# A change to a kernel

A Trainium2 kernel in Tile for eight cores. Each change is traced through the code before it is run; then its result is given, and at the end why.

## The inputs

From the reference program:

~~~python
D_MODEL = 2048
BATCH = 1
SEQ = 512
DEPTH = 1
CHUNK = 64
QBLOCK = 128
FOX_HEADS = 16
FOX_HEAD_DIM = 64
FOX_WIDTH = FOX_HEADS * FOX_HEAD_DIM
MLA_HEADS = 8
MLA_NOPE_DIM = 128
MLA_ROPE_DIM = 64
MLA_V_DIM = 128
MLA_Q_LORA = 512
MLA_KV_LORA = 256
MLA_QK_DIM = MLA_NOPE_DIM + MLA_ROPE_DIM
MLA_WIDTH = MLA_HEADS * MLA_V_DIM
ROPE_THETA = 10000.0
D_FF = 4 * D_MODEL
LN_EPS = 1e-5
RMS_EPS = 1e-6
N_ADA = 6
IN_SPLITS = (3 * FOX_WIDTH, FOX_HEADS, MLA_Q_LORA, MLA_KV_LORA, MLA_ROPE_DIM, D_MODEL, D_MODEL)
D_IN = sum(IN_SPLITS)
kernel_name = 'hybrid_fox_mla_sqrelu_block'
_drawn_inputs = setup_float32
def setup_float32(seed: int = 0) -> dict:
    key = jax.random.key(0)
    ks = jax.random.split(key, 24)
    beta = (8.0 * DEPTH) ** -0.25
    f32 = jnp.float32
    def nrm(k, shape, fan_in, mult=1.0):
        return jax.random.normal(k, shape, f32) * (fan_in ** -0.5) * mult
    def gain(k, shape):
        return 1.0 + 0.02 * jax.random.normal(k, shape, f32)
    def bias(k, shape):
        return 0.02 * jax.random.normal(k, shape, f32)
    return {
        'x': jax.random.normal(ks[0], (BATCH, SEQ, D_MODEL), f32),
        'c': jax.random.normal(ks[1], (BATCH, D_MODEL), f32),
        'w_ada': nrm(ks[2], (DEPTH, D_MODEL, N_ADA * D_MODEL), D_MODEL),
        'b_ada': bias(ks[3], (DEPTH, N_ADA * D_MODEL)),
        'w_in': nrm(ks[4], (DEPTH, D_MODEL, D_IN), D_MODEL),
        'b_forget': jax.random.uniform(ks[5], (DEPTH, FOX_HEADS), f32, minval=1.0, maxval=5.0),
        'g_q_norm': gain(ks[6], (DEPTH, MLA_Q_LORA)),
        'w_q_up': nrm(ks[7], (DEPTH, MLA_Q_LORA, MLA_HEADS * MLA_QK_DIM), MLA_Q_LORA),
        'g_kv_norm': gain(ks[8], (DEPTH, MLA_KV_LORA)),
        'w_kv_up': nrm(ks[9], (DEPTH, MLA_KV_LORA, MLA_HEADS * (MLA_NOPE_DIM + MLA_V_DIM)), MLA_KV_LORA),
        'w_branch_fox': nrm(ks[10], (DEPTH, FOX_WIDTH, D_MODEL), FOX_WIDTH),
        'w_branch_mla': nrm(ks[11], (DEPTH, MLA_WIDTH, D_MODEL), MLA_WIDTH),
        'w_out': nrm(ks[12], (DEPTH, D_MODEL, D_MODEL), D_MODEL, beta),
        'ln1_g': gain(ks[13], (DEPTH, D_MODEL)),
        'ln1_b': bias(ks[14], (DEPTH, D_MODEL)),
        'w_mlp_up': nrm(ks[15], (DEPTH, D_MODEL, D_FF), D_MODEL),
        'w_mlp_down': nrm(ks[16], (DEPTH, D_FF, D_MODEL), D_FF, beta),
        'ln2_g': gain(ks[17], (DEPTH, D_MODEL)),
        'ln2_b': bias(ks[18], (DEPTH, D_MODEL)),
    }
def setup_float32(seed=0):
    import zlib
    import numpy as np
    out = dict(_drawn_inputs(seed))
    spreads = {}
    factors = {'g_q_norm': 8.0,
     'w_q_up': 3.512,
     'g_kv_norm': 8.0,
     'ln1_g': 2.758,
     'ln1_b': 2.81,
     'ln2_g': 2.83,
     'ln2_b': 2.843}
    for name, (base, spread) in spreads.items():
        noise = np.random.default_rng([zlib.crc32(name.encode()), seed]).standard_normal(out[name].shape)
        drawn = base * np.exp(spread * noise) if base else spread * noise
        out[name] = __import__('jax').numpy.asarray(drawn.astype(out[name].dtype))
    for name, factor in factors.items():
        out[name] = (out[name] * factor).astype(out[name].dtype)
    return out
def setup_inputs():
    return {k: jnp.asarray(v).astype(jnp.bfloat16) for k, v in setup_float32(0).items()}
~~~

## The kernel

This version passes the check below.

~~~python
import math
import numpy as np
import ml_dtypes
from concourse import bass, mybir
F32 = mybir.dt.float32
BF = mybir.dt.bfloat16
ACT = mybir.ActivationFunctionType
ALU = mybir.AluOpType
AX = mybir.AxisListType
GROUPS = [list(range(8))]
ALL = ("core_a", "core_b", "hbm")
P = 128
D = 2048
S = 512
ALPHA = 2.0 ** 0.25
LN_EPS = 1e-5
RMS_EPS = 1e-6
CW = 106
MLA_SCALE = 192.0 ** -0.5
def input_shard_spec():
    return {
        "x": (None, None, ALL),
        "w_q_up": (None, None, ALL),
        "w_kv_up": (None, None, ALL),
        "w_branch_fox": (None, None, ALL),
        "w_branch_mla": (None, None, ALL),
        "w_out": (None, None, ALL),
        "w_mlp_up": (None, None, ALL),
        "w_mlp_down": (None, ALL, None),
        "ln1_g": (None, ALL),
        "ln1_b": (None, ALL),
        "ln2_g": (None, ALL),
        "ln2_b": (None, ALL),
    }
def _const_tables():
    bf = ml_dtypes.bfloat16
    ident = np.eye(P, dtype=np.float32)
    q = np.arange(P)[:, None]
    k = np.arange(P)[None, :]
    mask_f = np.where(k <= q, 0.0, -1e30)
    mask_m = np.where(k // 64 <= q // 64, 0.0, -1e30)
    g = CW * np.arange(8)[:, None] + np.arange(P)[None, :]
    valid = np.arange(P)[None, :] < CW
    isq = ((g >= 16) & (g < 528) & valid).astype(np.float32)
    iskv = ((g >= 528) & (g < 784) & valid).astype(np.float32)
    mats = [ident, mask_f, mask_m]
    selrot = np.zeros((P, P), np.float32)
    for i in range(64):
        p = 528 + 256 + i - 7 * CW
        selrot[p, i] = 1.0
        if i >= 32:
            selrot[p, 64 + i - 32] = -1.0
        else:
            selrot[p, 64 + i + 32] = 1.0
    fold = np.tile(np.eye(64, dtype=np.float32), (2, 2))
    mats += [selrot, fold]
    pos = np.arange(S, dtype=np.float32)
    inv = (10000.0 ** (-np.arange(0, 64, 2, dtype=np.float32) / 64)).astype(np.float32)
    ang = inv[:, None] * pos[None, :]
    cos = np.concatenate([np.cos(ang)] * 2, 0)
    sin = np.concatenate([np.sin(ang)] * 2, 0)
    return (
        np.ascontiguousarray(np.stack(mats, 1)).astype(bf),
        np.concatenate([cos, sin], 0).astype(bf),
        np.eye(16, dtype=np.float32),
        np.ascontiguousarray(np.stack([isq.T, iskv.T], 2)[:CW]).astype(bf),
        np.ones((8 * CW,), bf),
    )
def kernel(tc, ins, outs):
    nc = tc.nc
    mats_np, tabs_np, eye16_np, own_np, one_np = _const_tables()
    mats_d = nc.inline_tensor(mats_np, name="mats")
    tabs_d = nc.inline_tensor(tabs_np, name="tabs")
    eye_d = nc.inline_tensor(eye16_np, name="eye16")
    own_d = nc.inline_tensor(own_np, name="own")
    one_d = nc.inline_tensor(one_np, name="onevec")
    gcat = nc.dram_tensor("gcat", [8 * CW], BF)
    out = outs[0]
    with tc.sbuf_pool(name="main", bufs=1) as MP, tc.psum_pool(name="ps", bufs=1) as PS:
        def ring(shape, dtype, name):
            return MP.tile(shape, dtype, name=name, tag="w", bufs=20)
        def vring(shape, dtype, name):
            return MP.tile(shape, dtype, name=name, tag="v", bufs=7)
        def gbuf(name):
            return MP.tile([P, 8, 512], BF, name=name, tag="g8", bufs=4)
        def t(shape, dtype, name, bufs=1, tag=None):
            return MP.tile(shape, dtype, name=name, tag=tag or name, bufs=bufs)
        def f2(shape, dtype, name):
            return MP.tile(shape, dtype, name=name, tag="f2", bufs=8)
        def psA(shape, dtype=F32, name="psa"):
            return PS.tile(shape, dtype, name=name, tag="A", bufs=4)
        def psS(shape, dtype=F32, name="pss"):
            return PS.tile(shape, dtype, name=name, tag="S", bufs=2)
        def psT(shape, dtype=BF, name="pst"):
            return PS.tile(shape, dtype, name=name, tag="T", bufs=2)
        def exchange(dst, src, stream=None, **kw):
            with tc.collective(replica_groups=GROUPS, shared_outs=[dst], sems=1, stream=stream) as cc:
                (recv,) = cc.sems
                inc = cc.remote_dma_broadcast_einops(dst, src, remote_sem=recv, **kw)
                cc.wait_inc(recv, inc, acquire=[dst])
        mm = nc.tensor.matmul
        V = nc.vector
        A = nc.scalar
        GP = nc.gpsimd
        EN = mybir.EngineType
        A.preload_act_table_set("natural_log_exp_and_others")
        pid = nc.sync.partition_id()
        paced = []
        def wload(dst, src, eng=None):
            d = (eng or nc.sync).dma_start(out=dst, in_=src)
            depth = 4 if len(paced) < 5 else 3 if len(paced) < 12 else 2
            if len(paced) >= depth:
                tc.add_manual_dep(d.ins, paced[-depth].ins.name,
                                  mybir.DependencyInfo(mybir.DependencyClass.Sync, mybir.DependencyReason.DATA), reason="paced load")
            paced.append(d)
            return d
        def load_ada(v):
            tiles = []
            src = ins["w_ada"][0, :, bass.ds(pid * 256 + v * D, 256)].rearrange("(p k) c -> p k c", k=16)
            for h in range(2):
                a = ring([P, 8, 256], BF, f"ada{v}_{h}")
                wload(a[:], src[:, 8 * h:8 * h + 8, :])
                tiles.append(a)
            return tiles
        held = {}
        def hold(name, inst):
            tc.add_manual_dep(held[name].ins, inst.ins.name,
                              mybir.DependencyInfo(mybir.DependencyClass.Sync, mybir.DependencyReason.DATA), reason="exchanges first")
        def load_win(col, width, name):
            wt = ring([P, 16, width], BF, name)
            held[name] = wload(wt[:], ins["w_in"][0, :, bass.ds(col, width)].rearrange("(k p) c -> p k c", p=P))
            return wt
        ada = {}
        ms_region = tc.manual_schedule(engines={EN.SP, EN.PE, EN.DVE, EN.Activation})
        ms_region.__enter__()
        mats = t([P, 5, P], BF, "mats_sb")
        A.dma_start(out=mats[:, 0:1, :], in_=mats_d[:, 0:1, :])
        ident = mats[:, 0, :]
        xo = t([P, 4, 256], BF, "xo")
        A.dma_start(out=xo[:], in_=ins["x"][0].rearrange("(b p) d -> p b d", p=P))
        cT = t([P, 16], BF, "cT")
        A.dma_start(out=cT[:], in_=ins["c"][0, :].rearrange("(p k) -> p k", p=P))
        rows = t([8, 256], BF, "rows")
        GP.dma_start(out=gcat[0:16], in_=one_d[0:16])
        GP.dma_start(out=gcat[784:848], in_=one_d[784:848])
        GP.dma_start(out=gcat[16:528], in_=ins["g_q_norm"][0, :])
        GP.dma_start(out=gcat[528:784], in_=ins["g_kv_norm"][0, :])
        ada[1] = load_ada(1)
        nc.sync.dma_start(out=rows[0:6, :], in_=ins["b_ada"][0].rearrange("(v d) -> v d", v=6)[:, bass.ds(pid * 256, 256)])
        nc.sync.dma_start(out=rows[6:7, :], in_=ins["ln1_g"][:, :])
        nc.sync.dma_start(out=rows[7:8, :], in_=ins["ln1_b"][:, :])
        wc = load_win(pid * CW + 3072, CW, "wc")
        bfor = t([16, 1], BF, "bfor")
        nc.sync.dma_start(out=bfor[:], in_=ins["b_forget"][0, :].unsqueeze(1))
        own = t([CW, 1, 2], BF, "own")
        nc.sync.dma_start(out=own[:], in_=own_d[:, bass.ds(pid, 1), :])
        gown = t([CW, 1], BF, "gown")
        nc.sync.dma_start(out=gown[:], in_=gcat[bass.ds(pid * CW, CW)].unsqueeze(1))
        onehot = t([P, 2], F32, "onehot")
        nc.sync.dma_start(out=onehot[64:80, :], in_=eye_d[:, bass.ds(pid * 2, 2)])
        nc.sync.dma_start(out=onehot[96:112, :], in_=eye_d[:, bass.ds(pid * 2, 2)])
        whi = vring([P, 16, CW], BF, "whi")
        wlo = vring([P, 16, CW], BF, "wlo")
        wk = load_win(pid * P + 1024, P, "wk")
        ada[0] = load_ada(0)
        wq = load_win(pid * P, P, "wq")
        wv = load_win(pid * P + 2048, P, "wv")
        nc.sync.dma_start(out=mats[:, 1:5, :], in_=mats_d[:, 1:5, :])
        ones_bf = t([P, P], BF, "ones_bf")
        V.memset(ones_bf[:], 1.0)
        epsc = t([P, 4], F32, "epsc")
        V.memset(epsc[:, 0:2], 0.0)
        V.memset(epsc[:, 2:4], LN_EPS / ALPHA ** 2 * D / 8)
        ones_row = f2([P, S], F32, "ones_row")
        V.memset(ones_row[:], 1.0)
        qa = [t([112, S], BF, f"qa{h}") for h in range(2)]
        ka = [t([112, S], BF, f"ka{h}") for h in range(2)]
        for h in range(2):
            GP.memset(qa[h][64:96, :], 0.0)
            GP.memset(ka[h][64:96, :], 0.0)
        wqu = t([P, 5, 256], BF, "wqu")
        wkv = t([P, 4, 256], BF, "wkv")
        GP.memset(wqu[:, 0, :], 0.0)
        GP.memset(wkv[:, 0, :], 0.0)
        GP.memset(wkv[:, 3, :], 0.0)
        th = t([P, 16], F32, "th")
        A.activation(th[:], cT[:], ACT.Exp, scale=-1.0)
        sc = t([P, 16], F32, "sc")
        V.tensor_scalar(out=sc[:], in0=th[:], scalar1=1e30, scalar2=1.0, op0=ALU.min, op1=ALU.add)
        V.reciprocal(sc[:], sc[:])
        V.tensor_tensor(out=sc[:], in0=sc[:], in1=cT[:], op=ALU.mult)
        scb = t([P, 16, 2], BF, "scb")
        V.tensor_copy(scb[:, :, 0], sc[:])
        V.tensor_tensor(out=scb[:, :, 1], in0=sc[:], in1=scb[:, :, 0], op=ALU.subtract)
        xt = t([P, 2, S], BF, "xt")
        xps = []
        for j in range(2):
            xp = psT([P, S], BF, "xp")
            for b in range(4):
                nc.tensor.transpose(out=xp[:, b * P:(b + 1) * P], in_=xo[:, b, j * P:(j + 1) * P], identity=ident)
            xps.append(xp)
        def mod_mm(vs):
            ps = psS([P, len(vs), 2, 2], F32, "modp")
            for i, v in enumerate(vs):
                for j in range(2):
                    for k in range(16):
                        mm(ps[:, i, j, :], ada[v][k // 8][:, k % 8, j * P:(j + 1) * P], scb[:, k, :], start=k == 0, stop=k == 15)
            return ps
        def mod_sum(ps, vs, name):
            sums = t([P, len(vs), 2], F32, name)
            V.tensor_reduce(out=sums[:], in_=ps[:], axis=AX.X, op=ALU.add)
            return sums
        def mod_cols(vs, name):
            return mod_sum(mod_mm(vs), vs, name)
        warm = psA([P, S], name="warm")
        def keep_warm(n):
            for i in range(n):
                mm(warm[:], ident, xo[:, 0:2, :].rearrange("p b d -> p (b d)"), start=True, stop=True)
        keep_warm(4)
        def send_mod(v, name):
            mps = mod_cols((v,), f"mod{v}")
            ms = t([P, 2], F32, f"ms{v}")
            last = V.scalar_tensor_tensor(out=ms[:], in0=mps[:, 0, :], scalar=float(v), in1=vec[:, :, v], op0=ALU.add, op1=ALU.add)
            g = t([P, 8, 2], F32, f"mg{v}")
            exchange(g[:], ms[:], stream="st", repeat="R p f -> S p R f")
            return g, last
        vps = psS([P, 2, 8], BF, "vps")
        for j in range(2):
            nc.tensor.transpose(out=vps[:, j, :], in_=rows[:, j * P:(j + 1) * P], identity=mats[0:8, 0, 0:8])
        vec = t([P, 2, 8], F32, "vec")
        V.tensor_copy(vec[:], vps[:])
        mgs, last = send_mod(1, "scale")
        xT = [gbuf(f"xT{j}") for j in range(2)]
        for i, (j, ts) in enumerate([(0, slice(0, 256)), (0, slice(256, S)), (1, slice(0, S))]):
            last = V.tensor_copy(xt[:, j, ts], xps[j][:, ts])
            exchange(xT[j][:, :, ts], xt[:, j, ts], stream=("h0", "h1", "d0")[i], repeat="R p f -> S p R f")
        hold("wk", last)
        keep_warm(7)
        pcs = [psA([P, 256], name="pc") for _ in range(2)]
        DTS = [2 * r + j for j in range(2) for r in range(8)]
        def c_part(j, h):
            for q in range(2):
                for e, w in enumerate((whi, wlo)):
                    for r in range(4 * q, 4 * q + 4):
                        dt = 2 * r + j
                        mm(pcs[h][0:CW, :], w[:, dt, :], xT[j][:, r, 256 * h:256 * h + 256], start=e + dt == 0, stop=e == 1 and dt == 15)
        uT = [vring([P, 4, S], BF, f"uT{j}") for j in range(4)]
        def U(dt):
            return uT[2 * (dt % 2) + dt // 8][:, dt // 2 % 4, :]
        def make_u(j):
            for r in range(8):
                dt = 2 * r + j
                s1 = mgs[:, r, j:j + 1]
                s2 = mgh[:, r, j:j + 1]
                if r % 3 < 2 and r < 7:
                    V.tensor_scalar(out=U(dt), in0=xT[j][:, r, :], scalar1=s1, scalar2=s2, op0=ALU.mult, op1=ALU.add)
                else:
                    A.activation(U(dt), xT[j][:, r, :], ACT.Identity, bias=s2, scale=s1)
        wss = {}
        def scale_w(w, name, quads=((0, 0), (0, 1), (1, 0), (1, 1)), act=()):
            if name not in wss:
                wss[name] = ring([P, 16, P], BF, name)
            for j, q in quads:
                ds4 = slice(8 * q + j, 8 * q + 8, 2)
                if (j, q) in act:
                    for r in range(4 * q, 4 * q + 4):
                        A.activation(wss[name][:, 2 * r + j, :], w[:, 2 * r + j, :], ACT.Copy, scale=mgs[:, r, j:j + 1])
                else:
                    V.tensor_tensor(out=wss[name][:, ds4, :], in0=w[:, ds4, :],
                                    in1=mgs[:, 4 * q:4 * q + 4, j:j + 1].broadcast_to([P, 4, P]), op=ALU.mult)
        def kq_part(p, name, a=0, b=16):
            for i in range(a, b):
                dt = DTS[i]
                mm(p[:], wss[name][:, dt, :], xT[dt % 2][:, dt // 2, :], start=i == 0, stop=i == 15)
        def shift_bias(w, n, name):
            bp = psS([P, 2], F32, name + "p")
            for dt in range(16):
                mm(bp[0:n, :], w[:, dt, :], shl[:, dt // 2, dt % 2, :], start=dt == 0, stop=dt == 15)
            b = t([n, 1], F32, name)
            V.tensor_reduce(out=b[:], in_=bp[0:n, :], axis=AX.X, op=ALU.add)
            return b
        def w_hi(j, r):
            A.activation(whi[:, 2 * r + j, :], wc[:, 2 * r + j, :], ACT.Copy, scale=mgs[:, r, j:j + 1])
        def w_lo(j, r):
            dt = 2 * r + j
            V.scalar_tensor_tensor(out=wlo[:, dt, :], in0=wc[:, dt, :], scalar=mgs[:, r, j:j + 1], in1=whi[:, dt, :],
                                   op0=ALU.mult, op1=ALU.subtract)
        V.tensor_tensor(out=whi[:, 0:8:2, :], in0=wc[:, 0:8:2, :], in1=mgs[:, 0:4, 0:1].broadcast_to([P, 4, CW]), op=ALU.mult)
        for j in range(2):
            for r in range(8):
                if j or r > 3:
                    w_hi(j, r)
                w_lo(j, r)
        gof = t([CW, 1], F32, "gof")
        V.tensor_copy(gof[:], gown[:])
        for j in range(2):
            for h in range(2):
                c_part(j, h)
        scale_w(wk, "wks")
        pk = psA([P, S], name="pk")
        kq_part(pk, "wks", 0, 8)
        mgh, last = send_mod(0, "shift")
        kq_part(pk, "wks", 8, 16)
        shl = t([P, 8, 2, 2], BF, "shl")
        V.tensor_copy(shl[:, :, :, 0], mgh[:])
        V.tensor_tensor(out=shl[:, :, :, 1], in0=mgh[:], in1=shl[:, :, :, 0], op=ALU.subtract)
        scale_w(wq, "wqs", ((0, 0), (0, 1)), ((0, 1),))
        cb = shift_bias(wc, CW, "cb")
        cv = f2([CW, S], F32, "cv")
        chi = t([CW, S], BF, "cs")
        csq = f2([CW, S], BF, "csq")
        for h in range(2):
            hs = slice(256 * h, 256 * h + 256)
            V.tensor_scalar(out=cv[:, hs], in0=pcs[h][0:CW, :], scalar1=cb[:], scalar2=gof[:], op0=ALU.add, op1=ALU.mult)
            chi_op = A.copy(chi[:, hs], cv[:, hs])
        for h in range(2):
            hs = slice(256 * h, 256 * h + 256)
            A.activation(csq[:, hs], pcs[h][0:CW, :], ACT.Square, bias=cb[:])
        cgh = gbuf("cgh")
        cgl = gbuf("cgl")
        exchange(cgh[0:CW], chi[:], stream="h0", repeat="R p f -> S p R f")
        scale_w(wq, "wqs", ((1, 0), (1, 1)))
        kb = shift_bias(wk, P, "kb")
        pq = psA([P, S], name="pq")
        kq_part(pq, "wqs")
        rsp = psS([P, 4, 2], F32, "rsp")
        for b in range(4):
            mm(rsp[:, b, :], csq[:, b * P:(b + 1) * P], own[:, 0, :], start=True, stop=True)
        scale_w(wv, "wvs")
        rss = t([P, 8], F32, "rss")
        V.tensor_copy(rss[:], rsp[:].rearrange("p a b -> p (a b)"))
        rsg = t([P, 8, 8], F32, "rsg")
        exchange(rsg[:], rss[:], stream="st", repeat="R p f -> S p R f")
        qb = shift_bias(wq, P, "qb")
        V.tensor_scalar(out=qb[:], in0=qb[:], scalar1=0.125, scalar2=None, op0=ALU.mult)
        pv = psA([P, 4, P], name="pv")
        for b in range(4):
            for i, dt in enumerate(DTS):
                mm(pv[:, b, :], xT[dt % 2][:, dt // 2, b * P:(b + 1) * P], wss["wvs"][:, dt, :], start=i == 0, stop=i == 15)
        make_u(0)
        FG = slice(64, 80)
        nbf = t([16, 1], F32, "nbf")
        V.tensor_scalar(out=nbf[:], in0=bfor[:], scalar1=-1.0, scalar2=None, op0=ALU.mult)
        fy = f2([P, S], F32, "fy")
        V.tensor_scalar(out=fy[FG], in0=cgh[0:16, 0, :], scalar1=-1.0, scalar2=nbf[:], op0=ALU.mult, op1=ALU.add)
        fa = f2([P, S], F32, "fa")
        A.activation(fa[FG], fy[FG], ACT.Abs)
        A.activation(fa[FG], fa[FG], ACT.Exp, scale=-1.0)
        A.activation(fa[FG], fa[FG], ACT.Ln, bias=1.0)
        for h in range(2):
            V.tensor_scalar(out=ka[h][0:64, :], in0=pk[64 * h:64 * h + 64, :], scalar1=kb[64 * h:64 * h + 64, :], scalar2=None, op0=ALU.add)
        for h in range(2):
            A.activation(qa[h][0:64, :], pq[64 * h:64 * h + 64, :], ACT.Identity, bias=qb[64 * h:64 * h + 64, :], scale=0.125)
        make_u(1)
        V.scalar_tensor_tensor(out=fa[FG], in0=fy[FG], scalar=0.0, in1=fa[FG], op0=ALU.max, op1=ALU.add)
        fc = f2([P, S], F32, "fc")
        V.tensor_tensor_scan(out=fc[FG], data0=ones_row[FG], data1=fa[FG], initial=0.0, op0=ALU.mult, op1=ALU.add)
        V.tensor_copy(ka[0][FG, :], fc[FG])
        V.tensor_tensor(out=ka[0][96:112, :], in0=fc[FG], in1=ka[0][FG, :], op=ALU.subtract)
        V.tensor_copy(ka[1][FG, :], ka[0][FG, :])
        V.tensor_copy(ka[1][96:112, :], ka[0][96:112, :])
        clo = t([CW, S], BF, "rkv")
        V.tensor_tensor(out=clo[:], in0=cv[:], in1=chi[:], op=ALU.subtract)
        exchange(cgl[0:CW], clo[:], stream="h1", repeat="R p f -> S p R f")
        vb = shift_bias(wv, P, "vb")
        vf = t([P, 4, P], BF, "vf")
        V.tensor_copy(vf[:], pv[:])
        for h in range(2):
            for base in (64, 96):
                GP.tensor_copy(qa[h][base:base + 16, :], onehot[base:base + 16, h:h + 1].broadcast_to([16, S]))
        wg = []
        for s in range(2):
            src = ins["w_in"][0, :, bass.ds(pid * 256 + 3920 + s * D, 256)].rearrange("(k p) c -> p k c", p=P)
            for h in range(2):
                w = ring([P, 8, 256], BF, f"wg{s}_{h}")
                held[f"wg{s}_{h}"] = wload(w[:], src[:, 8 * h:8 * h + 8, :])
                wg.append(w)
            if s == 0:
                hold("wg0_0", chi_op)
                nc.sync.dma_start(out=wqu[16:CW, 0, 0:192], in_=ins["w_q_up"][0, 0:90, :])
                nc.sync.dma_start(out=wqu[0:CW, 1:4, 0:192], in_=ins["w_q_up"][0, 90:408, :].rearrange("(r p) c -> p r c", p=CW))
                nc.sync.dma_start(out=wqu[0:104, 4, 0:192], in_=ins["w_q_up"][0, 408:512, :])
                nc.sync.dma_start(out=wkv[104:CW, 0, :], in_=ins["w_kv_up"][0, 0:2, :])
                nc.sync.dma_start(out=wkv[0:CW, 1:3, :], in_=ins["w_kv_up"][0, 2:214, :].rearrange("(r p) c -> p r c", p=CW))
                nc.sync.dma_start(out=wkv[0:42, 3, :], in_=ins["w_kv_up"][0, 214:256, :])
                tabs = t([P, S], BF, "tabs_sb")
                nc.sync.dma_start(out=tabs[:], in_=tabs_d[:])
        bc4 = t([P, 4, 256], BF, "bc4")
        for i, nme in enumerate(("ln1_g", "ln1_b", "ln2_g", "ln2_b")):
            nc.sync.dma_start(out=bc4[:, i, :], in_=ins[nme][0, :].partition_broadcast(P))
        wbr = []
        for nme in ("w_branch_fox", "w_branch_mla"):
            w = ring([P, 8, 256], BF, nme)
            wload(w[:], ins[nme][0].rearrange("(k p) c -> p k c", p=P))
            wbr.append(w)
        wo = []
        for h in range(2):
            w = ring([P, 8, 256], BF, f"wo{h}")
            wload(w[:], ins["w_out"][0, h * 1024:(h + 1) * 1024, :].rearrange("(k p) c -> p k c", p=P))
            wo.append(w)
        for v in (2, 4, 3, 5):
            ada[v] = load_ada(v)
        w1 = []
        for h in range(8):
            w = ring([P, 2, 1024], BF, f"w1_{h}")
            held[f"w1_{h}"] = wload(w[:], ins["w_mlp_up"][0, h * 256:(h + 1) * 256, :].rearrange("(k p) c -> p k c", p=P))
            w1.append(w)
        w2 = []
        for h in range(8):
            w = ring([P, D], BF, f"w2_{h}")
            held[f"w2_{h}"] = wload(w[:], ins["w_mlp_down"][0, h * P:(h + 1) * P, :])
            w2.append(w)
        tg = [vring([P, 4, 256], F32, f"tg{h}") for h in range(2)]
        gps = {}
        def gates_mm(half, s, j, a=0, b=16):
            hs = slice(half * 256, half * 256 + 256)
            if j == 0 and a == 0:
                gps[half, s] = psA([P, 2, 256], name="gp")
            gp = gps[half, s]
            for dt in range(a, b):
                mm(gp[:, j, :], wg[2 * s + dt // 8][:, dt % 8, j * P:(j + 1) * P], U(dt)[:, hs],
                   start=dt == 0, stop=dt == 15)
        def gates_act(half, s):
            ge = f2([P, 2, 256], F32, "ge")
            A.activation(ge[:], gps[half, s][:], ACT.Exp, scale=-1.0)
            V.tensor_scalar(out=ge[:], in0=ge[:], scalar1=1e18, scalar2=None, op0=ALU.min)
            A.activation(ge[:], ge[:], ACT.Ln, bias=1.0)
            A.activation(tg[half][:, 2 * s:2 * s + 2, :], ge[:], ACT.Exp, scale=-1.0)
        def gates(half, s):
            gates_mm(half, s, 0)
            gates_mm(half, s, 1)
            gates_act(half, s)
        rtot = t([P, 4, 2], F32, "rtot")
        V.tensor_reduce(out=rtot[:].rearrange("p a b -> p (a b)"), in_=rsg[:].rearrange("p r f -> p f r"), axis=AX.X, op=ALU.add)
        V.tensor_scalar(out=rtot[:, :, 0], in0=rtot[:, :, 0], scalar1=1.0 / (512 * MLA_SCALE ** 2),
                        scalar2=RMS_EPS / MLA_SCALE ** 2, op0=ALU.mult, op1=ALU.add)
        V.tensor_scalar(out=rtot[:, :, 1], in0=rtot[:, :, 1], scalar1=1.0 / 256, scalar2=RMS_EPS, op0=ALU.mult, op1=ALU.add)
        rroot = t([P, 4, 2], F32, "rroot")
        A.activation(rroot[:], rtot[:], ACT.Ln)
        A.activation(rroot[:], rroot[:], ACT.Exp, scale=-0.5)
        rhl = [t([P, 4, 2], BF, f"rhl{e}") for e in range(2)]
        V.tensor_copy(rhl[0][:], rroot[:])
        V.tensor_tensor(out=rhl[1][:], in0=rroot[:], in1=rhl[0][:], op=ALU.subtract)
        for n, r0, r1 in ((CW, 0, 4), (104, 4, 5)):
            A.activation(wqu[0:n, r0:r1, 192:224], wqu[0:n, r0:r1, 160:192], ACT.Copy, scale=-1.0)
            A.copy(wqu[0:n, r0:r1, 224:256], wqu[0:n, r0:r1, 128:160])
        gates_mm(0, 0, 0)
        gates_mm(0, 0, 1)
        rbc = {}
        for i in (1, 0):
            rp = psA([P, S], name="rp")
            for b in range(4):
                for e in range(2):
                    mm(rp[:, b * P:(b + 1) * P], rhl[e][:, b, i:i + 1].broadcast_to([P, P]), ident, start=e == 0, stop=e == 1)
            rb = f2([P, S], F32, "rb")
            A.copy(rb[:], rp[:])
            rbc[i] = rb
        tabq = f2([P, S], F32, "tabq")
        def hilo(ps, scale_bc, name):
            full = f2([P, S], F32, name + "f")
            V.tensor_tensor(out=full[:], in0=ps[:], in1=scale_bc[:], op=ALU.mult)
            hi = t([P, S], BF, name)
            A.copy(hi[:], full[:])
            lo = t([P, S], BF, name + "l")
            V.tensor_tensor(out=lo[:], in0=full[:], in1=hi[:], op=ALU.subtract)
            return hi, lo
        mla = {}
        def fill_k():
            pkn = psA([P, S], name="pkn")
            for i, src in enumerate((cgh, cgl)):
                for r in range(4):
                    mm(pkn[:], wkv[0:CW, r, 0:P], src[0:CW, 4 + r, :], start=i + r == 0, stop=i * r == 3)
            V.tensor_tensor(out=tabq[:], in0=rbc[0][:], in1=tabs[:], op=ALU.mult)
            mla["k"] = hilo(pkn, rbc[1], "kn")
            gates_act(0, 0)
        def fill_q():
            pqn = psA([P, S], name="pqn")
            for i, src in enumerate((cgh, cgl)):
                for r in range(5):
                    n = 104 if r == 4 else CW
                    mm(pqn[:], wqu[0:n, r, 0:P], src[0:n, r, :], start=i + r == 0, stop=i * r == 4)
            mla["q"] = hilo(pqn, rbc[0], "qn")
        ybuf = [t([P, 2, 256], BF, f"y{h}") for h in range(2)]
        kr = t([P, S], BF, "kr")
        qr = t([P, S], BF, "qr")
        vm = t([P, 4, P], BF, "vm")
        def fill_kr():
            pra = psA([P, S], name="pra")
            mm(pra[:], mats[0:CW, 3, :], cgh[0:CW, 7, :], start=True, stop=True)
            krp = f2([P, S], BF, "krp")
            V.tensor_tensor(out=krp[:], in0=pra[:], in1=tabs[:], op=ALU.mult)
            return krp
        def fold_kr(krp):
            prb = psA([P, S], name="prb")
            mm(prb[:], mats[:, 4, :], krp[:], start=True, stop=True)
            A.copy(kr[:], prb[:])
        def fill_qr():
            pqr = psA([P, S], name="pqr")
            for r in range(5):
                n = 104 if r == 4 else CW
                mm(pqr[:], wqu[0:n, r, P:256], cgh[0:n, r, :], start=r == 0, stop=r == 4)
            V.tensor_tensor(out=qr[:], in0=pqr[:], in1=tabq[:], op=ALU.mult)
        def fill_vm():
            pvm = psA([P, 4, P], name="pvm")
            for b in range(4):
                for r in range(4):
                    mm(pvm[:, b, :], cgh[0:CW, 4 + r, b * P:(b + 1) * P], wkv[0:CW, r, P:256], start=r == 0, stop=r == 3)
            for b in range(4):
                A.activation(vm[:, b, :], pvm[:, b, :], ACT.Copy, scale=rroot[:, b, 1:2])
        g1h, s2p, gpr, bpr = [t([P, 2], F32, n) for n in ("g1h", "s2p", "gpr", "bpr")]
        def fill_gate1():
            mp2 = mod_cols((2,), "mod1")
            V.tensor_tensor(out=g1h[:], in0=mp2[:, 0, :], in1=vec[:, :, 2], op=ALU.add)
            V.tensor_scalar(out=g1h[:], in0=g1h[:], scalar1=1.0 / ALPHA, scalar2=None, op0=ALU.mult)
        mod2 = {}
        def mod2_mm(v):
            mod2[v] = mod_cols((v,), f"mod{v}")
        def mod2_g():
            V.scalar_tensor_tensor(out=s2p[:], in0=mod2[4][:, 0, :], scalar=1.0, in1=vec[:, :, 4], op0=ALU.add, op1=ALU.add)
            V.tensor_tensor(out=gpr[:], in0=vec[:, :, 6], in1=s2p[:], op=ALU.mult)
        def mod2_b():
            V.tensor_tensor(out=bpr[:], in0=mod2[3][:, 0, :], in1=vec[:, :, 3], op=ALU.add)
            V.tensor_tensor(out=s2p[:], in0=vec[:, :, 7], in1=s2p[:], op=ALU.mult)
            V.tensor_tensor(out=bpr[:], in0=bpr[:], in1=s2p[:], op=ALU.add)
        def att_s(kind, qi):
            w = (qi + 1) * P
            qs = slice(qi * P, qi * P + P)
            sp = psS([P, S], F32, "sp")
            if kind < 2:
                mm(sp[:, 0:w], qa[kind][:, qs], ka[kind][:, 0:w], start=True, stop=False)
                mm(sp[:, w - P:w], ident, mats[:, 1, :], start=False, stop=True)
            else:
                (kn, knl), (qn, qnl) = mla["k"], mla["q"]
                mm(sp[:, 0:w], qn[:, qs], kn[:, 0:w], start=True, stop=False)
                mm(sp[:, 0:w], qn[:, qs], knl[:, 0:w], start=False, stop=False)
                mm(sp[:, 0:w], qnl[:, qs], kn[:, 0:w], start=False, stop=False)
                mm(sp[:, 0:w], qr[:, qs], kr[:, 0:w], start=False, stop=False)
                mm(sp[:, w - P:w], ident, mats[:, 2, :], start=False, stop=True)
            nm = t([P, 1], F32, "nm", bufs=4)
            V.tensor_reduce(out=nm[:], in_=sp[:, 0:w], axis=AX.X, op=ALU.max, negate=True)
            pe = t([P, S], BF, "pe", bufs=4)
            sm = t([P, 1], F32, "sm", bufs=4)
            A.activation(pe[:, 0:w], sp[:, 0:w], ACT.Exp, bias=nm[:], accum_out=sm[:])
            return pe, sm
        def att_n(kind, qi, pe, sm):
            w = (qi + 1) * P
            rs = t([P, 1], F32, "rs", bufs=4)
            V.reciprocal(rs[:], sm[:])
            V.tensor_scalar(out=pe[:, 0:w], in0=pe[:, 0:w], scalar1=rs[:], scalar2=None, op0=ALU.mult)
        def att_t(kind, qi, pe, sm):
            pt = psT([P, 4, P], BF, "pt")
            for kb in range(qi + 1):
                nc.tensor.transpose(out=pt[:, kb, :], in_=pe[:, kb * P:(kb + 1) * P], identity=ident)
            pT = t([P, 4, P], BF, "pT", bufs=4)
            if kind == 2:
                A.copy(pT[:, 0:qi + 1, :], pt[:, 0:qi + 1, :])
            else:
                V.tensor_copy(pT[:, 0:qi + 1, :], pt[:, 0:qi + 1, :])
            return pT
        def att_v(kind, qi, half, pT):
            yp = psA([P, P], name="yp")
            vv = vf if kind < 2 else vm
            for kb in range(qi + 1):
                mm(yp[:], vv[:, kb, :], pT[:, kb, :], start=kb == 0, stop=kb == qi)
            o = slice((qi % 2) * P, (qi % 2) * P + P)
            if kind < 2:
                r = slice(64 * kind, 64 * kind + 64)
                V.tensor_scalar(out=ybuf[half][r, 0, o], in0=yp[r, :], scalar1=vb[r, :], scalar2=None, op0=ALU.add)
            else:
                A.copy(ybuf[half][:, 1, o], yp[:])
        mgb = []
        mts = {}
        bps = {}
        yg = []
        def branch_mm(half, s, j):
            if j == 0:
                bps[half, s] = psA([P, 2, 256], name="bp")
            for r in range(8):
                mm(bps[half, s][:, j, :], wbr[s][:, r, j * P:(j + 1) * P], yg[half][:, r, s * 256:s * 256 + 256], start=r == 0, stop=r == 7)
        def branch(half, s, done=False):
            if not done:
                branch_mm(half, s, 0)
                branch_mm(half, s, 1)
            bp = bps[half, s]
            mt = t([P, 2, 256], BF, f"mt{s}", tag="pT", bufs=4)
            V.tensor_tensor(out=mt[:], in0=bp[:], in1=tg[half][:, 2 * s:2 * s + 2, :], op=ALU.mult)
            mts[half, s] = mt
            if s == 1:
                ml = t([P, 2, 256], BF, "ml", tag=f"y{half}")
                last = V.tensor_tensor(out=ml[:], in0=mts[half, 0][:], in1=mt[:], op=ALU.add)
                hold(("w1_5", "w1_7")[half], last)
                g = gbuf(f"mgb{half}")
                mgb.append(g)
                exchange(g[:].rearrange("p r (t f) -> p r t f", t=2), ml[:], stream=f"h{half}", repeat="R p t f -> S p R t f")
        def send_y(half):
            g = gbuf(f"yg{half}")
            yg.append(g)
            exchange(g[:].rearrange("p r (t f) -> p r t f", t=2), ybuf[half][:], stream=f"h{half}",
                     repeat="R p t f -> S p R t f")
        units = [(k, 2 * h + q, h) for h in range(2) for ks in ((0, 1), (2,)) for q in range(2) for k in ks]
        fill = {1: [fill_k], 2: [fill_q, lambda: mla.update(kr=fill_kr())],
                3: [fill_qr, fill_vm, lambda: fold_kr(mla["kr"]), lambda: gates_mm(0, 1, 0)],
                4: [lambda: gates_mm(0, 1, 1, 0, 8)],
                5: [lambda: (gates_mm(0, 1, 1, 8, 16), gates_act(0, 1))],
                6: [lambda: gates_mm(1, 0, 0, 0, 8)], 7: [lambda: gates_mm(1, 0, 0, 8, 16)], 8: [fill_gate1],
                9: [lambda: gates_mm(1, 0, 1, 0, 8)], 10: [lambda: (gates_mm(1, 0, 1, 8, 16), gates_act(1, 0))],
                12: [lambda: branch_mm(0, 0, 0)], 13: [lambda: branch_mm(0, 0, 1)], 14: [lambda: gates_mm(1, 1, 0, 0, 8)]}
        stS, stT = {}, {}
        n = len(units)
        for i in range(n + 3):
            if i < n:
                stS[i] = att_s(*units[i][:2])
            if 1 <= i <= n:
                att_n(*units[i - 1][:2], *stS[i - 1])
            for f in fill.get(i, []):
                f()
            if 2 <= i <= n + 1:
                stT[i - 2] = att_t(*units[i - 2][:2], *stS[i - 2])
            if i >= 3:
                att_v(*units[i - 3], stT[i - 3])
                if i - 3 == n // 2 - 1:
                    send_y(0)
                if i - 3 == n - 1:
                    send_y(1)
        zz = []
        ug = []
        rstd1 = []
        zqs = []
        sg1 = []
        schls = []
        ops = {}
        def wout(half, j, a=0, b=16):
            if j == 0 and a == 0:
                zz.append(t([P, 2, 256], BF, f"z{half}", tag=f"ka{half}"))
                zqs.append(t([P, 2, 256], BF, "zq", tag=("knl", "qnl")[half]))
            if a == 0:
                ops[half, j] = psA([P, 256], name="op")
            op = ops[half, j]
            for k in range(a, b):
                mm(op[:], wo[k // 8][:, k % 8, j * P:(j + 1) * P], mgb[half][:, k // 2, (k % 2) * 256:(k % 2) * 256 + 256],
                   start=k == 0, stop=k == 15)
        def wout_out(half, j):
            z, zq, op = zz[half], zqs[half], ops[half, j]
            V.scalar_tensor_tensor(out=z[:, j, :], in0=op[:], scalar=g1h[:, j:j + 1], in1=xt[:, j, half * 256:half * 256 + 256],
                                   op0=ALU.mult, op1=ALU.add)
            V.tensor_tensor(out=zq[:, j, :], in0=z[:, j, :], in1=z[:, j, :], op=ALU.mult)
        def ln1_stats(half):
            z, zq = zz[half], zqs[half]
            sp = psS([P, 4], F32, "stp")
            for i, src in enumerate((z, zq)):
                for b in range(2):
                    for j in range(2):
                        mm(sp[:, 2 * i + b:2 * i + b + 1], src[:, j, b * P:(b + 1) * P], ones_bf[:, 0:1], start=j == 0, stop=j == 1)
            st = t([P, 4], F32, "st", bufs=2)
            V.tensor_tensor(out=st[:], in0=sp[:], in1=epsc[:], op=ALU.add)
            sg = t([P, 8, 4], F32, "sg", bufs=2)
            exchange(sg[:], st[:], stream="st", repeat="R p f -> S p R f")
            sg1.append(sg)
        def ln1_scale(half):
            sg = sg1[half]
            tot = t([P, 4], F32, "tot", bufs=2)
            V.tensor_reduce(out=tot[:], in_=sg[:].rearrange("p r f -> p f r"), axis=AX.X, op=ALU.add)
            m2 = t([P, 2], F32, "m2", bufs=2)
            V.tensor_tensor(out=m2[:], in0=tot[:, 0:2], in1=tot[:, 0:2], op=ALU.mult)
            V.scalar_tensor_tensor(out=m2[:], in0=m2[:], scalar=-1.0 / D, in1=tot[:, 2:4], op0=ALU.mult, op1=ALU.add)
            sc4 = t([P, 4], F32, f"sc4{half}")
            A.activation(m2[:], m2[:], ACT.Ln, scale=1.0 / D)
            A.activation(sc4[:, 0:2], m2[:], ACT.Exp, scale=-0.5)
            V.scalar_tensor_tensor(out=sc4[:, 2:4], in0=tot[:, 0:2], scalar=-1.0 / D, in1=sc4[:, 0:2], op0=ALU.mult, op1=ALU.mult)
            rstd1.append(sc4)
            dgs = [f2([P, 4, P], BF, "dg") for _ in range(2)]
            for i in range(2):
                A.activation(dgs[0][:, i, :], ident, ACT.Copy, scale=sc4[:, i:i + 1])
            shi = t([P, 4], BF, "shi", bufs=2)
            V.tensor_copy(shi[:], sc4[:])
            slo = t([P, 4], F32, f"slo{half}")
            V.tensor_tensor(out=slo[:], in0=sc4[:], in1=shi[:], op=ALU.subtract)
            for i in range(2, 4):
                V.tensor_scalar(out=dgs[0][:, i, :], in0=ident, scalar1=sc4[:, i:i + 1], scalar2=None, op0=ALU.mult)
            for i in range(4):
                if i < 3:
                    V.tensor_scalar(out=dgs[1][:, i, :], in0=ident, scalar1=slo[:, i:i + 1], scalar2=None, op0=ALU.mult)
                else:
                    A.activation(dgs[1][:, i, :], ident, ACT.Copy, scale=slo[:, i:i + 1])
            schls.append(dgs)
        zgs = {}
        def ln1_zg(half):
            zgs[half] = f2([P, 2, 256], F32, "zg")
            for j in range(2):
                V.tensor_scalar(out=zgs[half][:, j, :], in0=zz[half][:, j, :], scalar1=gpr[:, j:j + 1], scalar2=None, op0=ALU.mult)
        def ln1_bc(half):
            z, schl = zz[half], schls[half]
            bps2 = [psS([P, 2, P], F32, "bcp"), psA([P, 2, P], name="bcn")]
            for i, bp in enumerate(bps2):
                for e, dg in enumerate(schl):
                    mm(bp[:].rearrange("p a b -> p (a b)"), ones_bf[:], dg[:, 2 * i:2 * i + 2, :].rearrange("p a b -> p (a b)"),
                       start=e == 0, stop=e == 1)
            t1 = f2([P, 2, 256], F32, "t1")
            w1s = f2([P, 2, 256], F32, "w1s")
            rb, nb = [bp[:].rearrange("p a b -> p (a b)") for bp in bps2]
            u2 = t([P, 2, 256], BF, "u2", tag=f"qa{half}")
            g = gbuf(f"ug{half}")
            ug.append(g)
            for j in range(2):
                A.activation(w1s[:, j, :], nb, ACT.Identity, bias=bpr[:, j:j + 1], scale=gpr[:, j:j + 1])
                V.tensor_tensor(out=t1[:, j, :], in0=zgs[half][:, j, :], in1=rb, op=ALU.mult)
                last = V.tensor_tensor(out=u2[:, j, :], in0=t1[:, j, :], in1=w1s[:, j, :], op=ALU.add)
                exchange(g[:, :, j * 256:j * 256 + 256], u2[:, j, :], stream=f"{'hd'[j]}{half}", repeat="R p f -> S p R f")
            if half == 0:
                hold("w2_0", last)
        hT = [vring([P, 8, 256], BF, f"hT{h}") for h in range(2)]
        def up(half, hts):
            for pair in [hts[i:i + 2] for i in range(0, len(hts), 2)]:
                hps = [psA([P, 256], name="hp") for _ in pair]
                for j in range(2):
                    for hp, ht in zip(hps, pair):
                        for r in range(8):
                            k = 2 * r + j
                            mm(hp[:], w1[r][:, j, ht * P:(ht + 1) * P], ug[half][:, r, j * 256:j * 256 + 256], start=k == 0, stop=k == 15)
                for hp, ht in zip(hps, pair):
                    rl = t([P, 256], BF, "rl", bufs=3)
                    A.activation(rl[:], hp[:], ACT.Relu)
                    V.tensor_tensor(out=hT[half][:, ht, :], in0=rl[:], in1=rl[:], op=ALU.mult)
        g2 = t([P, 256], F32, "g2")
        gneg = t([P, 256], F32, "gneg")
        V.tensor_scalar(out=gneg[:], in0=bc4[:, 2, :], scalar1=-1.0 / D, scalar2=None, op0=ALU.mult)
        def gate2():
            gc = t([P, 2], F32, "gc")
            V.tensor_tensor(out=gc[:], in0=mod_cols((5,), "mod5")[:, 0, :], in1=vec[:, :, 5], op=ALU.add)
            gh = t([P, 2], BF, "gh")
            V.tensor_copy(gh[:], gc[:])
            gl = t([P, 2], F32, "gl")
            V.tensor_tensor(out=gl[:], in0=gc[:], in1=gh[:], op=ALU.subtract)
            dgs = []
            for src in (gc, gl):
                dg = f2([P, 2, P], BF, "g2d")
                for j in range(2):
                    A.activation(dg[:, j, :], ident, ACT.Copy, scale=src[:, j:j + 1])
                dgs.append(dg)
            return dgs
        def gate2_bc(dgs):
            g2p = psS([P, 256], F32, "g2p")
            for e, dg in enumerate(dgs):
                mm(g2p[:], ones_bf[:], dg[:].rearrange("p a b -> p (a b)"), start=e == 0, stop=e == 1)
            A.copy(g2[:], g2p[:])
        x1 = []
        def residual(half):
            for b in (2 * half, 2 * half + 1):
                x = t([P, 256], F32, "x1", tag="pe", bufs=4)
                zt = psT([P, 2, P], BF, "zt")
                for j in range(2):
                    nc.tensor.transpose(out=zt[:, j, :], in_=zz[half][:, j, (b % 2) * P:(b % 2) * P + P], identity=ident)
                s4 = rstd1[half]
                V.tensor_scalar(out=x[:], in0=zt[:].rearrange("p a b -> p (a b)"), scalar1=s4[:, b % 2:b % 2 + 1],
                                scalar2=s4[:, 2 + b % 2:3 + b % 2], op0=ALU.mult, op1=ALU.add)
                V.scalar_tensor_tensor(out=x[:], in0=x[:], scalar=ALPHA, in1=bc4[:, 0, :], op0=ALU.mult, op1=ALU.mult)
                V.scalar_tensor_tensor(out=x[:], in0=bc4[:, 1, :], scalar=ALPHA, in1=x[:], op0=ALU.mult, op1=ALU.add)
                x1.append(x)
        parts, rvs, rr, sts, sgs, outs_d, sqs, obs, rss2, rgs = {}, {}, {}, {}, {}, {}, {}, {}, {}, {}
        WHOLE = [(0, 256, 2)]
        SPLIT = [(0, 192, 2), (192, 64, 8)]
        def down_mm(b, pieces, i, ch):
            c0, w, per = pieces[i]
            half = b // 2
            ts = slice((b % 2) * P, (b % 2) * P + P)
            key = (b, i)
            if ch == 0:
                parts[key] = (vring if w >= 192 else f2)([P, 8, w], BF, f"part{b}_{i}")
            last = ch == 8 // per - 1
            dst = parts[key][:, per * ch:per * ch + per, :]
            n = per // 2 if last else per
            for h in range(per // n):
                dp = psA([P, n, w], name="dp")
                for ht in range(8):
                    r0 = per * ch + n * h
                    rhs = w2[ht][:].rearrange("p (r c) -> p r c", r=8)[:, r0:r0 + n, c0:c0 + w]
                    mm(dp[:], hT[half][:, ht, ts], rhs, start=ht == 0, stop=ht == 7)
                if i == 1 and h == 1:
                    V.tensor_copy(dst[:, n:per], dp[:])
                else:
                    A.copy(dst[:, n * h:n * h + n], dp[:])
            if last:
                rvs[key] = (ring if w >= 192 else f2)([P, 8, w], BF, f"rv{b}_{i}")
                exchange(rvs[key][:], parts[key][:], stream=f"d{(b + i) % 2}", rearrange="R p S f -> S p R f")
        def ln2_sum(b, pieces, i):
            c0, w, _ = pieces[i]
            cs = slice(c0, c0 + w)
            np_ = len(pieces)
            if i == 0:
                sts[b] = t([P, 2, np_ + 1], F32, f"st2_{np_}", bufs=2 if np_ == 1 else 1)
                V.memset(sts[b][:, 0, np_:], 0.0)
                V.memset(sts[b][:, 1, np_:], LN_EPS * D ** 2 / 8)
                rr[b] = t([P, 256], F32, "r", tag=("cs", "rkv")[b % 2])
            rv, st, r = rvs[b, i], sts[b], rr[b]
            if b == 3:
                ap = psS([P, w], F32, "ap")
                for k in range(8):
                    mm(ap[:], ident, rv[:, k, :], start=k == 0, stop=k == 7)
            else:
                for h in (4, 2):
                    V.tensor_tensor(out=rv[:, 0:h, :], in0=rv[:, 0:h, :], in1=rv[:, h:2 * h, :], op=ALU.add)
                ap = t([P, w], F32, "ap", tag="pT", bufs=4)
                V.tensor_tensor(out=ap[:], in0=rv[:, 0, :], in1=rv[:, 1, :], op=ALU.add)
            a3 = t([P, 256], F32, "a3", tag=("vf", "vm")[b % 2])
            V.tensor_tensor(out=a3[:, cs], in0=ap[:], in1=g2[:, cs], op=ALU.mult)
            V.scalar_tensor_tensor(out=r[:, cs], in0=a3[:, cs], scalar=1.0, in1=x1[b][:, cs], op0=ALU.mult, op1=ALU.add,
                                   accum_out=st[:, 0, i:i + 1])
        def ln2_sq(b, pieces, i):
            c0, w, _ = pieces[i]
            cs = slice(c0, c0 + w)
            r, st = rr[b], sts[b]
            rq2 = t([P, 256], F32, "rq2", tag="pT", bufs=4)
            sqs[b] = A.activation(rq2[:, cs], r[:, cs], ACT.Square, scale=D ** 0.5, accum_out=st[:, 1, i:i + 1])
        def ln2_send(b, pieces):
            n = len(pieces) + 1
            sg = t([P, 8, 2, n], F32, f"sg2_{n}")
            exchange(sg[:], sts[b][:], stream="st" if b < 3 else "sl", repeat="R p f i -> S p R f i")
            sgs[b] = sg
            rg = f2([P, 256], F32, "rg")
            V.tensor_tensor(out=rg[:], in0=rr[b][:], in1=bc4[:, 2, :], op=ALU.mult)
            rgs[b] = rg
        def ln2_out(b):
            sg = sgs[b]
            tot = t([P, 2], F32, "tot2", bufs=2)
            V.tensor_reduce(out=tot[:], in_=sg[:].rearrange("p r f i -> p f r i"), axis=AX.XY, op=ALU.add)
            m2 = t([P, 1], F32, "m22", bufs=2)
            V.scalar_tensor_tensor(out=m2[:], in0=tot[:, 0:1], scalar=tot[:, 0:1], in1=tot[:, 1:2], op0=ALU.mult, op1=ALU.subtract)
            V.scalar_tensor_tensor(out=rgs[b][:], in0=gneg[:], scalar=tot[:, 0:1], in1=rgs[b][:], op0=ALU.mult, op1=ALU.add)
            rs = t([P, 1], F32, "rs2", bufs=2)
            A.activation(m2[:], m2[:], ACT.Ln, scale=-1.0 / D ** 2)
            A.activation(rs[:], m2[:], ACT.Exp, scale=-0.5)
            rss2[b] = rs
        def ln2_last(b):
            ob = t([P, 256], BF, "ob", bufs=2)
            V.scalar_tensor_tensor(out=ob[:], in0=rgs[b][:], scalar=rss2[b][:], in1=bc4[:, 3, :], op0=ALU.mult, op1=ALU.add)
            obs[b] = ob
        def ln2_gather(b):
            ob = obs[b]
            og = ring([P, 8, 256], BF, f"og{b}")
            for i, tk in enumerate([slice(0, P)] if b < 3 else [slice(0, 64), slice(64, P)]):
                exchange(og[tk], ob[tk], stream=f"h{b % 2}" if b < 3 else f"o{i}", repeat="R p f -> S p R f")
                outs_d[b] = nc.sync.dma_start(out=out[0, b * P + tk.start:b * P + tk.stop, :], in_=og[tk].rearrange("p r f -> p (r f)"))
        branch(0, 0, True)
        branch(0, 1)
        gates_mm(1, 1, 0, 8, 16)
        gates_mm(1, 1, 1)
        gates_act(1, 1)
        branch(1, 0)
        branch(1, 1)
        wout(0, 0)
        wout_out(0, 0)
        wout(0, 1)
        wout_out(0, 1)
        mod2_mm(4)
        ln1_stats(0)
        mod2_g()
        ln1_zg(0)
        ln1_scale(0)
        wout(1, 0)
        mod2_mm(3)
        mod2_b()
        ln1_bc(0)
        wout(1, 1)
        wout_out(1, 0)
        wout_out(1, 1)
        g2d = gate2()
        up(0, (0, 1))
        ln1_stats(1)
        gate2_bc(g2d)
        ln1_zg(1)
        ln1_scale(1)
        up(0, (2, 3))
        up(0, (4,))
        ln1_bc(1)
        up(0, (5,))
        up(0, (6, 7))
        residual(0)
        up(1, (0, 1, 2, 3))
        residual(1)
        up(1, (4, 5, 6, 7))
        for b in range(4):
            order = [(WHOLE, 0, ch) for ch in range(4)] if b < 3 else [(SPLIT, 0, ch) for ch in range(4)] + [(SPLIT, 1, 0)]
            for n, (pieces, i, ch) in enumerate(order):
                if b and n == len(order) - 1:
                    ln2_out(b - 1)
                    ln2_last(b - 1)
                    ln2_gather(b - 1)
                down_mm(b, pieces, i, ch)
                if b and n == 0:
                    ln2_sum(b - 1, WHOLE, 0)
                if b and n == len(order) - 3:
                    ln2_sq(b - 1, WHOLE, 0)
                    ln2_send(b - 1, WHOLE)
        for i in range(2):
            ln2_sum(3, SPLIT, i)
            ln2_sq(3, SPLIT, i)
        ln2_send(3, SPLIT)
        ln2_out(3)
        ln2_last(3)
        ln2_gather(3)
        tc.add_manual_dep(outs_d[2].ins, sqs[3].ins.name,
                          mybir.DependencyInfo(mybir.DependencyClass.Sync, mybir.DependencyReason.DATA), reason="moments first")
        ms_region.__exit__(None, None, None)
~~~

## The check

Each version is built for the chip and then run in the instruction-level simulator with its race detector on. The run must end, and the outputs must be finite and agree with the reference within bounds. A version can fail by a data race, a semaphore race, a deadlock, NaN or inf, wrong values, a read of memory that it has not written, or a refusal by the build. The simulator fills memory that was never written with NaN and refuses most reads of bytes that still belong to an earlier tile. Tile gives a tile its slot at its first write; tiles of one tag take their slots in the order in which the code first writes them, while other ready work may be reordered; a deadlock over slots is found when the kernel is built.

## Change 1, to the kernel above

~~~diff
--- before.py
+++ after.py
@@ -300,6 +300,7 @@
         pk = psA([P, S], name="pk")
         kq_part(pk, "wks", 0, 8)
         mgh, last = send_mod(0, "shift")
+        hold("wv", last)
         kq_part(pk, "wks", 8, 16)
         shl = t([P, 8, 2, 2], BF, "shl")
         V.tensor_copy(shl[:, :, :, 0], mgh[:])
~~~

### Trace

1. The only hunk adds `hold("wv", last)` after `mgh, last = send_mod(0, "shift")`. It puts a Sync edge on the load of `wv` (SP queue; `ring` tile, tag "w", 20 slots, [128,16,128] bf16 = 4096 bytes per partition). `last` is rebound to the DVE `scalar_tensor_tensor` that writes `ms0`. No shape, index, PSUM bank or allocation changes.

2. Direction of the edge. `hold` calls `tc.add_manual_dep(held[name].ins, inst.ins.name, ...)`. `wload` uses the same argument order, with `d.ins` first and `paced[-depth]` second, and there the new load waits on the older one. So the DMA that fills `wv` now waits for the write of `ms0`. The name exists: `wv = load_win(pid * P + 2048, P, "wv")` stores `held["wv"]`. Both instructions are already traced, and the awaited one is later in the code, as in `hold("wk", last)`.

3. Does a data input of `last` come from `wv` or a later SP load? `last` reads the `mod0` sums and `vec`. The sums need `ada[0]` (loaded before `wq`) and `scb`; `vec` needs `rows`. The pacing runs backward only, with `wq` and `ada0_*` before `wv`. No value comes from `wv`.

4. Are the exchanges queued on SP behind `wv`? The `mgs` exchange must finish before `w_lo` and `scale_w(wk, ...)`, which precede `last` on DVE. The issuing engine is not printed. The code does print `hold(("w1_5", "w1_7")[half], last)`: `w1_5` waits for `ml`, which needs `yg[0]` from an exchange coded after the SP load of `w1_5`. Exchanges in SP code order would hang the base there, and the base passes, so this suspicion falls.

5. Does the blocked SP load `mats[:, 1:5, :]`, next after `wv`, feed anything before `last`? Reads before `last` use `mats[:, 0, :]` and `mats[0:8, 0, 0:8]`, filled by the scalar-queue DMA. Whole-tile tracking would already have tied the transposes to a load behind the held `wk`, which waits for copies of those transposes. The overlap is therefore told apart, and this closes too.

6. What does engine order place before `last`? The region is `manual_schedule` over SP, PE, DVE and Activation, so those engines keep code order. On DVE, `scale_w(wk, "wks")` stands before `send_mod(0, "shift")`. On PE, `kq_part(pk, "wks", 0, 8)` reads `wks` before `mod_mm((0,))`. So `last` follows the four DVE writes of `wks` both directly and through PE.

7. Which tag does `wks` use? `wss[name] = ring([P, 16, P], BF, name)` gives tag "w" again. First writes of that tag in code order:
   - 1 and 2: `ada1_0`, `ada1_1`
   - 3: `wc`
   - 4: `wk`
   - 5 and 6: `ada0_0`, `ada0_1`
   - 7: `wq`
   - 8: `wv`
   - 9: `wks`
   - 10: `wqs`, then `wvs`

   Twenty slots make room for all, so no release is needed. The order of first writes still stands: the ninth may not get its slot before the eighth.

8. Running that order: numbers 1 to 3 go out. `wk` waits for the third `xt` copy, which needs no later "w" tile, so it goes, then numbers 5 to 7. Number 8, `wv`, waits for `last`. DVE passes `w_lo` and `gof`, then reaches the first write of `wks`, number 9, which must follow number 8. `last` is behind it on DVE. Cycle: `wv` load → `last` → `wks` first write → `wv` first write.

9. Do the passing holds show such an order to be harmless? `wk` waits for `xt` copies with no "w" first write by DVE in between. `wg0_0` waits for `chi_op`, earlier in code. `w1_5`, `w1_7` and `w2_0` wait for DVE work whose chain needs only "w" tiles written earlier: the later ones before it are SP loads it does not read, and `rv` and `og` come afterward. None crosses a first write as `wv` crosses `wks`, so none contradicts the cycle.

10. Other faults: the edge removes no wait, moves no read and adds no bytes, so no race or stale read is opened. The cycle of step 8 holds on every schedule, since both engine order and tag order are fixed. The forecast is a deadlock over slots, found while the kernel is built.

Verdict before the run: it deadlocks (chance of passing: 12 in 100).

### Result

The version deadlocked.

~~~text
concourse.bass_interp.DeadlockException: Deadlock detected!
Core 0, ins I-145, InstDMACopy from kernel.py::110 deadlocked waiting for instruction I-418, InstTensorScalarPtr from kernel.py::223 to complete in instruction I-145
Core 0, ins I-146, InstDMACopy from kernel.py::168 deadlocked waiting for instruction I-145, InstDMACopy from kernel.py::110 to start in instruction I-146
Core 0, ins I-369, InstTensorTensor from kernel.py::269 deadlocked waiting for instruction I-145, InstDMACopy from kernel.py::110 to start in instruction I-369
Core 0, ins I-370, InstTensorTensor from kernel.py::269 deadlocked waiting for instruction I-145, InstDMACopy from kernel.py::110 to start in instruction I-370
Core 0, ins I-370, InstTensorTensor from kernel.py::269 deadlocked waiting for instruction I-369, InstTensorTensor from kernel.py::269 to start in instruction I-370
Core 0, ins I-371, InstTensorTensor from kernel.py::269 deadlocked waiting for instruction I-370, InstTensorTensor from kernel.py::269 to start in instruction I-371
Core 0, ins I-374, InstMatmult from kernel.py::274 deadlocked waiting for instruction I-369, I
~~~

## Trying a fix

Step 8 found it: I-145, the `wv` load, waits for I-418, the `ms0` write; I-369, the first `wks` write, waits for I-145 to start. The message is cut. The held load must be coded after `wks`, beside its `hold`, so both orders agree.

~~~diff
--- before.py
+++ after.py
@@ -165,5 +165,4 @@
         ada[0] = load_ada(0)
         wq = load_win(pid * P, P, "wq")
-        wv = load_win(pid * P + 2048, P, "wv")
         nc.sync.dma_start(out=mats[:, 1:5, :], in_=mats_d[:, 1:5, :])
         ones_bf = t([P, P], BF, "ones_bf")
@@ -301,4 +300,5 @@
         kq_part(pk, "wks", 0, 8)
         mgh, last = send_mod(0, "shift")
+        wv = load_win(pid * P + 2048, P, "wv")
         hold("wv", last)
         kq_part(pk, "wks", 8, 16)
~~~

Tag "w" now runs `wq`, `wks`, `wv`, `wqs`, `wvs`; `wks` no longer waits for the held load, and `wqs` is first written after `last` on DVE. Loads keep their paced order, the tile count is unchanged, and `scale_w(wv, "wvs")` comes later. The new risk is an SP item needed before `last` but now behind `wv`; none of the loads moved that way, since `mats[:, 1:5, :]` moves ahead. A pass is expected. Chance of passing: 92 in 100.

The patched version passed the check.

The run confirms that coding the `wv` load after `wks` removes the cycle; the patched version was not run on a chip. The patch cures the fault for the check and keeps the hold. It gives up only the load's earlier place in the code and on SP. The cause's "must be coded after `wks`" is too strong: by the same rule, a tag of its own for `wks` would also untie the two, at a cost in space.

## Why change 1 failed

The rule that decides the case is stated with the check: tiles of one tag are first written in the order in which the code writes them. It binds even when the tag has slots free. Before the change it did no harm, because nothing that the `wv` load waited for, by its pacing or by its place on SP, needs a first write of `wks`, so the eighth tile of tag "w" could always start before the ninth.

On a chip. The build stops while the instructions are being ordered, so no program exists and nothing reaches a chip.

The trace in hindsight. The forecast was right. Steps 6 to 8 decided it and hold in what they need. Step 6 claims slightly too much: `kq_part(pk, "wks", 0, 8)` reads only the even slices, which the first two of the four `wks` writes fill, so by the slices read the path through PE covers only those two; DVE order covers all four, and the loop needs only the first. Step 4 rested on a comparison with `w1_5`, because the engine that issues an exchange is not printed. The result settles the doubt of step 9: first-write order binds even with slots free. The load of `mats[:, 1:5, :]` in step 5 is not part of the loop: it merely queued behind the `wv` load, and in the patched version it stands ahead of it.

To carry over. When a load is made to wait for a later instruction, list every tile of the load's tag first written between the two in code order. If the load is its tile's first write and the awaited instruction must come after such a write, through its data, through an engine kept in code order, or through a chain of both, the build deadlocks even with slots free.
